# A change to a kernel

A Trainium2 kernel in raw Bass. Each change is traced through the code before it is run; then its result is given, and at the end why.

## The inputs

From the reference program:

~~~python
D_MODEL = 1024
BATCH = 1
SEQ = 256
DEPTH = 2
GRID_W = 64
CTX_LEN = 256
HEAD_DIM = 64
N_BRANCH = 4
BRANCH_W = 256
A_WIDTH = 256
NA_HEADS = 4
NA_WIN_R = 8
NA_WIN_C = 16
GQA_Q_HEADS = 4
GQA_KV_HEADS = 2
GQA_GROUP = GQA_Q_HEADS // GQA_KV_HEADS
Q_BLOCK = 128
ROPE_THETA = 10000.0
RWKV_HEADS = 4
RW = RWKV_HEADS * HEAD_DIM
LORA_W = 64
LORA_A = 64
LORA_G = 128
RW_SHIFT = 3 * RW + LORA_W + LORA_A
D_FF = 2816
NORM_EPS = 1e-6
LN_X_EPS = 64e-5
COLS_A = 3 * A_WIDTH
COLS_NA = 3 * NA_HEADS * HEAD_DIM
COLS_GQA = (GQA_Q_HEADS + 2 * GQA_KV_HEADS) * HEAD_DIM
COLS_RW = RW_SHIFT + LORA_G
D_IN = COLS_A + COLS_NA + COLS_GQA + COLS_RW
kernel_name = 'hybrid_parallel_dit_block'
_drawn_inputs = setup_inputs
def setup_inputs(seed: int = 0) -> dict:
    key = jax.random.key(seed)
    ks = iter(jax.random.split(key, 40))
    L = DEPTH
    D = D_MODEL
    def nrm(shape, scale):
        return jax.random.normal(next(ks), shape, jnp.float32) * scale
    def unif(shape, lo, hi):
        return jax.random.uniform(next(ks), shape, jnp.float32, lo, hi)
    return {
        'x': nrm((BATCH, SEQ, D), 1.0),
        'c': nrm((BATCH, D), 1.0),
        'ctx': nrm((BATCH, CTX_LEN, D), 1.0),
        'c_ctx': nrm((D,), 1.0),
        'ada_w': nrm((L, D, 6 * D), 0.5 * D ** -0.5),
        'ada_b': nrm((L, 6 * D), 0.02),
        'norm_mix_pre': 1.0 + nrm((L, D), 0.02),
        'norm_mix_post': 1.0 + nrm((L, D), 0.02),
        'norm_ffn_pre': 1.0 + nrm((L, D), 0.02),
        'norm_ffn_post': 1.0 + nrm((L, D), 0.02),
        'w_in': nrm((L, D, D_IN), D ** -0.5),
        'conv_a': nrm((L, 3, A_WIDTH), 3 ** -0.5),
        'na_bias': nrm((L, NA_HEADS, 2 * NA_WIN_R - 1, 2 * NA_WIN_C - 1), 0.1),
        'q_norm': 1.0 + nrm((L, HEAD_DIM), 0.02),
        'k_norm': 1.0 + nrm((L, HEAD_DIM), 0.02),
        'rw_mu': unif((L, 2, RW_SHIFT), 0.0, 1.0),
        'rw_w0': unif((L, 2, RW), -6.5, -1.5),
        'rw_w2': nrm((L, 2, LORA_W, RW), 0.1 * LORA_W ** -0.5),
        'rw_a0': nrm((L, 2, RW), 0.1),
        'rw_a2': nrm((L, 2, LORA_A, RW), 0.5 * LORA_A ** -0.5),
        'rw_kk': 0.85 + nrm((L, RW), 0.05),
        'rw_ka': 1.0 + nrm((L, RW), 0.05),
        'rw_rk': nrm((L, RWKV_HEADS, HEAD_DIM), 0.1),
        'rw_g2': nrm((L, LORA_G, RW), LORA_G ** -0.5),
        'rw_ln_w': 1.0 + nrm((L, RW), 0.02),
        'rw_ln_b': nrm((L, RW), 0.02),
        'w_branch': nrm((L, N_BRANCH, BRANCH_W, D), BRANCH_W ** -0.5),
        'w_gate': nrm((L, D, N_BRANCH * D), D ** -0.5),
        'b_gate': nrm((L, N_BRANCH * D), 0.02),
        'w_o': nrm((L, D, D), D ** -0.5),
        'ffn_up': nrm((L, D, 2 * D_FF), D ** -0.5),
        'ffn_conv': nrm((L, 3, 2 * D_FF), 3 ** -0.5),
        'ffn_down': nrm((L, D_FF, D), D_FF ** -0.5),
    }
def setup_inputs(seed=0):
    import zlib
    import numpy as np
    out = dict(_drawn_inputs(seed))
    spreads = {}
    factors = {'norm_mix_pre': 3.723,
     'norm_mix_post': 6.622,
     'norm_ffn_pre': 4.966,
     'norm_ffn_post': 6.781,
     'na_bias': 57.782,
     'q_norm': 33.364,
     'k_norm': 28.719,
     'rw_w2': 57.715,
     'rw_a0': 8.0,
     'rw_kk': 30.665,
     'rw_ka': 4.247,
     'rw_ln_w': 64.0,
     'rw_ln_b': 64.0,
     'b_gate': 8.0}
    for name, (base, spread) in spreads.items():
        noise = np.random.default_rng([zlib.crc32(name.encode()), seed]).standard_normal(out[name].shape)
        drawn = base * np.exp(spread * noise) if base else spread * noise
        out[name] = jnp.asarray(drawn.astype(out[name].dtype))
    for name, factor in factors.items():
        out[name] = (out[name] * factor).astype(out[name].dtype)
    return out
~~~

## The kernel

This version passes the check below. Parts that the changes do not touch are left out, as marked.

~~~python
from contextlib import ExitStack
import numpy as np
import concourse.bass as bass
from concourse import mybir
F32 = mybir.dt.float32
F32R = mybir.dt.float32r
ALU = mybir.AluOpType
ACT = mybir.ActivationFunctionType
AX = mybir.AxisListType.X
P = 128
LAYERS = 2
DM = 1024
KT = DM // P
CTX = 256
LAT = 256
T = CTX + LAT
# ... lines 17 to 21 left out
HD = 64
HEADS = 4
CH = 64
NCH = T // CH
NB = T // P
# ... lines 27 to 43 left out
SHIFTS = [6, 2, 3, 4, 5, 0, 1]
# ... lines 45 to 77 left out
NBANK = 8
def constants():
# ... lines 80 to 98 left out
    tok = np.arange(LAT)
    n_freq = HD // 4
    inv = (np.float32(10000.0) ** (-np.arange(n_freq, dtype=np.float32) / np.float32(n_freq))).astype(np.float32)
    row, col = (tok // GRID_W).astype(np.float32), (tok % GRID_W).astype(np.float32)
# ... lines 103 to 113 left out
    tiles = range(4) if l == 0 else range(2, 4)
    return [(g, h, q) for g in "BC" for pair in HEAD_PAIRS[g] for q in tiles for h in pair]
def gates_in_step(l, step):
    n = len(GATE_TILES) * 2 // len(attention_units(l))
    return GATE_TILES[n * step:n * step + n]
def modulation_jobs(blocks):
    jobs = []
    for n, b in enumerate(blocks):
        jobs.append(("mod",) + b)
# ... lines 123 to 128 stand in the diff
MOD_FIRST = [(0, n) for n in range(8)]
MOD_FIRST_ORDER = [n for q in range(4) for n in (q, 4 + q)]
MOD_BEFORE = [(0, n) for n in range(8, 24)] + [(1, n) for n in range(8)]
MOD_AFTER = [(1, n) for n in range(8, 24)]
def fill_plan():
    def chunks(l):
        return [("chunk", l, d, c) for d in range(2) for c in CHUNK_FILL[l]]
# ... lines 136 to 139 left out
    before = [("att", 0, i) for i in (4, 10, 16, 22, 28)] + chunks(0) \
        + [("gap", 0, 1)] * 2 + [("gap", 0, 2)] * 2 + [("end", 0, 0)] * 3
    after = [("gap", 1, 0), ("att", 1, 4)] + chunks(1) + [("gap", 1, 1)] * 2 + [("gap", 1, 2)] * 2
    for blocks, points in ((MOD_BEFORE, before), (MOD_AFTER, after)):
        jobs = modulation_jobs(blocks)
# ... lines 145 to 149 left out
FILL = fill_plan()
# ... lines 151 to 162 left out
def job_list():
    jobs = []
    for l in range(LAYERS):
# ... lines 166 to 172 left out
        for i in range(0, n + 2, 2):
# ... lines 174 to 183 left out
            if i >= 2:
                jobs += [("PV", l, i - 2), ("PV", l, i - 1)]
        for d in range(2):
            jobs += [(k, l, d, p) for p in range(2) for k in ("LM1", "ln")]
            jobs += [("bon", l, d, p) for p in range(2)]
            jobs += [("tok", l, d, "v", p) for p in range(2)]
            for n, z in enumerate(LEVELS):
# ... lines 191 to 205 stand in the diff
                    jobs += [("gate", l, j, i) for j in (2 * J, 2 * J + 1)]
                if (J, i) == MEAN_AT:
                    jobs += [("mean", l, p) for p in range(2)]
                jobs += [("br", l, j, i) for j in (2 * J, 2 * J + 1)]
                jobs += [(READOUT[J, i], l, p) for p in range(2) if (J, i) in READOUT]
        jobs += [("wo", l, j) for j in range(8)]
        jobs += [("ss", l, 1)] + FILL.get(("gap", l, 1), [])
        jobs += [("ss", l, 2)] + FILL.get(("gap", l, 2), [])
        for j in range(FT):
            jobs += [("up", l, j, 0), ("up", l, j, 1)]
        jobs += [("down", l, j) for j in range(8)]
        jobs += [("ss", l, 3)] + FILL.get(("end", l, 0), [])
# ... lines 218 to 227 stand in the diff
        place[name] = k
        needs[name] = {owner[k]} - {None}
        count[k] += 1
        release[name] = owner[k] = (k, count[k])
# ... lines 232 to 241 stand in the diff
        owner[k:k + n] = [release[name]] * n
        g += n
    return place, release, needs
# ... lines 245 to 248 left out
        if (l, job[2]) in MOD_FIRST or job[1:] in MOD_GAP:
# ... lines 250 to 264 left out
    for job in JOB:
# ... lines 266 to 283 left out
def build(nc, a, out):
    ctx = ExitStack()
    with ctx:
        def sb(name, shape):
            return ctx.enter_context(nc.sbuf_tensor(name, shape, F32))
        def sem(name):
            return ctx.enter_context(nc.semaphore(name))
# ... lines 291 to 293 left out
        ring = sb("ring", [P, RING, KT, SLOT_N])
        cvec = sb("cvec", [P, KT, 2])
        mod = sb("mod", [P, LAYERS, 48, 2])
        amod = sb("amod", [P, 4, 8, 2])
        omu = sb("omu", [P, 14])
        oka = sb("oka", [P, 2])
# ... lines 300 to 307 stand in the diff
        mrow = sb("mrow", [P, 2, SLOT_N])
        ps = ctx.enter_context(nc.psum_tensor("ps", [P, NBANK, 512], F32))
# ... lines 310 to 313 left out
        ctx.enter_context(nc.sbuf_tensor("arena", [P, 172 * 256], F32))
        def at(name, kb, shape, dtype=F32):
            return nc.alloc_sbuf_tensor_at(name, [P] + shape, dtype, offset=base + 1024 * kb)
        X = at("X", 0, [KT, T])
        YB = at("YB", 16, [KT, T])
# ... lines 319 to 346 left out
        def K(name, n=P):
            return con[:, CON[name]:CON[name] + n]
# ... lines 349 to 352 left out
        def view(f, o, *dims):
# ... lines 354 to 357 left out
            if len(dims) == 3:
                return v.rearrange("p (a b c) -> p a b c", a=dims[0], b=dims[1])
# ... lines 360 to 366 stand in the diff
        sbuf2 = view(Ef, 1536, 4, T)
# ... lines 368 to 374 stand in the diff
        TT = at("TT", 80, [2, NB, 2, CH])
        TN = at("TN", 84, [2, NB, 2, CH])
        XS = at("XS", 88, [2, 2, NB, CH2])
# ... lines 378 to 384 stand in the diff
        ar = by_pass("ar", 118, 32, 2, NCH, 2, CH)
        zr = by_pass("zr", 164, 40, 2, T)
# ... lines 387 to 389 left out
        G = by_pass("G", 40, 140, 2, T)
        winv = by_pass("winv", 44, 144, 2, T)
        kk = by_pass("kk", 52, 148, 2, T)
# ... lines 393 to 398 left out
        tokm = {m: view(Xf, 1024 * i, NB, 256) for i, m in enumerate("abkv")}
        toka = view(Xf, 0, 2, NCH, HD)
        siglg = at("siglg", 130, [T])
        wprev, wdec, awinv, betaw, bonus_src = sg, G, aa, t1, ksc
        def side(x):
            return slice(HD * x, HD * x + HD)
# ... lines 405 to 423 left out
        mm_done = sem("mm_done")
        bank_free = [sem(f"bank_free{i}") for i in range(NBANK)]
# ... lines 426 to 435 left out
        p_sum = sem("p_sum")
        kap_done = sem("kap_done")
# ... lines 438 to 445 stand in the diff
        acc_lo = sem("acc_lo")
        u_hi = sem("u_hi")
# ... lines 448 to 473 left out
        awinv_done = sem("awinv_done")
        scaled_k = sem("scaled_k")
        unit_k = sem("unit_k")
        rho_done = sem("rho_done")
        decay_done = sem("decay_done")
        bonus_in = sem("bonus_in")
        state_zero = sem("state_zero")
# ... lines 481 to 490 left out
        dve_chain = sem("dve_chain")
        pool_chain = sem("pool_chain")
# ... lines 493 to 499 stand in the diff
            return v.rearrange("p b y (g two n) -> p b y g two n", two=2, n=z)[:, :, :, :, 0, :]
        def done_at(name):
            return JOB[name] + 1
        def filled(eng, name):
            eng.wait_ge(mm_done, done_at(name))
            return bank(name)
        def frees(name):
            return bank_free[RELEASE[name][0]]
        def emptied(eng, name):
            eng.wait_ge(frees(name), RELEASE[name][1])
# ... lines 510 to 527 left out
        def _(sp):
            def ada_first(n):
                o = MOD_FIRST_ORDER.index(n)
                if o >= FIRST_SLOTS:
                    sp.wait_ge(mm_done, done_at(("mod", 0, MOD_FIRST_ORDER[o - FIRST_SLOTS])))
# ... lines 533 to 590 left out
        def _(pool):
# ... lines 592 to 596 left out
            def load_small(l):
                nb = a["na_bias"]
                for h in range(HEADS):
                    for half in range(2):
# ... lines 601 to 603 left out
                        pool.dma_start(bm[half * HD:(half + 1) * HD, h, :, :], src).then_inc(small_in[l], 16)
            emptied(pool, ("modt", 0, 7))
            load_small(0)
            for l in range(LAYERS):
# ... lines 608 to 635 left out
                blk = lambda v: v.rearrange("p (c t) -> p c t", c=NCH)
# ... lines 637 to 641 left out
                def rate_over_decay(d):
                    for p in range(2):
                        pool.wait_ge(decay_done, 2 * (2 * l + d) + p + 1)
                        pool.tensor_tensor(awinv[d][:, p, :], aa[d][:, p, :], winv[d][:, p, :], ALU.mult)\
                            .then_inc(awinv_done, 1)
                def receptance(d):
                    it = 2 * l + d
                    pool.wait_ge(shift_done, 7 * it + 7)
                    if d == 1:
                        pool.wait_ge(beta_done, 2 * it)
                    for p in range(2):
# ... lines 653 to 666 stand in the diff
                    pool.wait_ge(wend_done, it + 1)
                    for p in range(2):
                        pool.wait_ge(kap_done, 2 * it + p + 1)
                        if d == 1:
                            pool.wait_ge(mm_done, done_at(("tok", l, 0, "k", p)))
                        pool.tensor_tensor(blk(kapw[:, p, :]), blk(zk[d][:, p, :]), ends(p), ALU.mult).then_inc(kapw_done, 1)
                    for p in range(2):
# ... lines 674 to 679 stand in the diff
                        v = vT[d][:, p, c0:T]
                        if d == 0:
                            bo = bon[:, p, c0:T]
                            pool.tensor_tensor(bo, bo, v, ALU.mult).then_inc(bonus_done, 1)
                        else:
# ... lines 685 to 688 left out
                            pool.tensor_tensor(bo, bo, rev, ALU.add).then_inc(bonus_done, 1)
# ... lines 690 to 702 left out
                pool.wait_ge(mm_done, done_at(("PV", l, len(units) - 1)))
                pool.dma_start(g2[:, :], a["g2"][l]).then_inc(g2_in, 16)
                bonus(0)
                before_decay(1)
# ... lines 707 to 713 stand in the diff
                pool.wait_ge(shift_done, 7 * (2 * l + 1) + 7)
                pool.wait_ge(mm_done, done_at(("tok", l, 1, "k", 1)))
# ... lines 716 to 721 left out
                pool.wait_ge(mm_done, done_at(("y23", l, 1, 1)))
                for x in range(2):
                    pool.wait_ge(gate_saved[x], 16 * 8 * (l + 1))
                for J in range(4):
                    if J >= 2:
                        pool.wait_ge(mm_done, done_at(("br", l, 2 * J - 3, 3)))
# ... lines 728 to 742 left out
                for j in range(FT):
                    pool.wait_ge(silu_done, l * FT + j + 1)
                    u = CU[:, j % 2, c0:c1]
                    pool.tensor_tensor(u, u, (rs, rt)[j % 2][:, c0:c1], ALU.mult).then_inc(u_ready, 1)
# ... lines 747 to 751 left out
        def _(act):
            links = [0]
            def link(ins):
                links[0] += 1
                ins.then_inc(act_chain, 1)
# ... lines 757 to 782 left out
            def fill(point):
                for job in FILL.get(point, []):
                    if job[0] == "mod":
                        s = filled(act, job)
                        n = MOD_NO[job[1:]]
                        if n >= 2:
                            act.wait_ge(mm_done, done_at(("modt",) + rows[n % 2]))
                        rows[n % 2] = job[1:]
                        act.activation(mrow[:, n % 2, :], s[:, 0:SLOT_N], ACT.Copy).then_inc(frees(job), 1)
            rows = [None, None]
            def norm_finish(l, k, src, dst):
# ... lines 794 to 798 left out
                for i in range(KT + 1):
                    if i < KT:
                        act.wait_ge(h_half, 8 * no + i + 1)
                        for s in ss:
                            v = src[:, i, 256 * s:256 * s + 256]
                            ins = act.activation(v, v, ACT.Identity, bias=mod[:, l, shift + i, s:s + 1],
                                                 scale=amod[:, k, i, s:s + 1])
# ... lines 806 to 819 left out
            def first_rows(i):
                act.wait_ge(first_gain, i // 2 + 1)
                act.wait_ge(h_half, i + 1)
                for x in range(2):
                    v = Z[:, i, 256 * x:256 * x + 256]
                    ins = act.activation(v, v, ACT.Identity, bias=mod[:, 0, i, x:x + 1], scale=amod[:, 0, i, x:x + 1])
# ... lines 826 to 838 left out
            for l in range(LAYERS):
# ... lines 840 to 896 left out
                def low_rank(d, p):
# ... lines 898 to 904 left out
                    act.activation(ksc[d][:, p, :], aa[d][:, p, :], ACT.Identity, bias=oka[:, p:p + 1],
                                   scale=hka[:, p:p + 1]).then_inc(kscale_done, 1)
# ... lines 907 to 914 left out
                def key_logs(d):
                    act.preload_act_table_set(ROOT_TABLE)
                    for p in range(2):
                        emptied(act, ("kss", l, d, p))
                        act.activation(t1[d][:, p, :], t1[d][:, p, :], ACT.Ln).then_inc(klog_done, 1)
# ... lines 920 to 986 left out
                for d in range(2):
                    it = 2 * l + d
                    def token_major(m, p):
                        s = filled(act, ("tok", l, d, m, p))
                        act.activation(tokm[m][:, :, 128 * p:128 * p + 128], s.rearrange("p (b n) -> p b n", b=NB),
                                       ACT.Copy).then_inc(frees(("tok", l, d, m, p)), 1)
# ... lines 993 to 1005 left out
                    for n, z in enumerate(LEVELS):
                        for p in range(2):
                            transposed(z, p)
                        for job in LEVEL_EXTRA(l, d, n):
# ... lines 1010 to 1012 left out
                            elif job[0] == "ta":
                                s = filled(act, job)
                                for y in range(2):
                                    ins = act.activation(toka[side(y), p, :, :].rearrange("p c n -> p (c n)"), s[side(y), y, :],
                                                         ACT.Copy)
                                ins.then_inc(frees(job), 1)
# ... lines 1019 to 1022 left out
                            elif job[0] == "al":
                                if p == 0:
                                    act.wait_ge(kap_done, 2 * it + 2)
                                    act.wait_ge(awinv_done, 2 * it + 2)
# ... lines 1027 to 1034 left out
                        if d == 0 and n == 4:
                            emptied(act, ("z", l, Z_G))
                            act.activation(siglg[:, c0:c1], Z[:, Z_G, c0:c1], ACT.Tanh, scale=0.5).then_inc(lg_tanh, 1)
                            act.wait_ge(rho_done, 2 * it + 2)
                            act.wait_ge(wend_done, it + 1)
                            for n in range(4, 7):
                                shift_copy(1, n)
                    for p in range(2):
# ... lines 1043 to 1059 stand in the diff
                            decay(1, c - 2)
                    for p in range(2 if d == 0 else 0):
                        s = filled(act, ("y1", l, d, p))
                        for y in range(2):
                            ins = act.activation(YB[side(y), 6 + p, c0:T], s[side(y), y, c0:T], ACT.Copy)
                        ins.then_inc(frees(("y1", l, d, p)), 1)
# ... lines 1066 to 1083 left out
                for J in range(4):
# ... lines 1085 to 1104 left out
                    for j in (2 * J, 2 * J + 1):
                        act.wait_ge(gated, added(l, j, GATE_ORDER[3]))
                        act.activation(AR[:, 0, j, c0:c1], ACC[:, j, c0:c1], ACT.Copy).then_inc(acc_hi, 1)
# ... lines 1108 to 1154 left out
        def _(dve):
# ... lines 1156 to 1171 left out
            def fill(point):
                for job in FILL.get(point, []):
                    if job[0] == "modt":
                        _, l, n = job
                        s = filled(dve, job)
                        b = vc(l, "ada_b", 2 * n, 2).unsqueeze(2).to_broadcast([P, 2, 2])
                        dve.tensor_tensor(mod[:, l, 2 * n:2 * n + 2, :], s[:, 0:4].rearrange("p (a s) -> p a s", a=2),
                                          b, ALU.add).then_inc(frees(job), 1)
            def gains(l, ks):
# ... lines 1181 to 1183 left out
                for k in ks:
                    m, g = ((8, "mix_pre"), (16, "mix_post"), (32, "ffn_pre"), (40, "ffn_post"))[k]
                    gb = vc(l, g, 0, 8).unsqueeze(2).to_broadcast([P, 8, 2])
                    if k % 2 == 0:
                        ins = dve.scalar_tensor_tensor(amod[:, k, :, :], mod[:, l, m:m + 8, :], 1.0, gb,
                                                       ALU.add, ALU.mult)
                    else:
                        ins = dve.tensor_tensor(amod[:, k, :, :], mod[:, l, m:m + 8, :], gb, ALU.mult)
# ... lines 1192 to 1247 left out
            for l in range(LAYERS):
# ... lines 1249 to 1347 left out
                def unit_keys(d, p):
                    it = 2 * l + d
                    dve.wait_ge(kroot_done, 2 * it + p + 1)
                    dve.scalar_tensor_tensor(kk[d][:, p, :], kk[d][:, p, :], KK_SCALE, t1[d][:, p, :],
                                             ALU.mult, ALU.mult).then_inc(unit_k, 1)
                def alpha(d, p):
                    it = 2 * l + d
                    dve.wait_ge(unit_k, 2 * it + p + 1)
                    dve.wait_ge(decay_done, 2 * it + p + 1)
                    dve.tensor_tensor(ar[d][:, p, :, 0, :], blk(kk[d][:, p, :]), blk(wprev[d][:, p, :]), ALU.mult)
                def beta(d, p):
                    it = 2 * l + d
                    dve.wait_ge(awinv_done, 2 * it + p + 1)
                    dve.tensor_tensor(kk[d][:, p, :], kk[d][:, p, :], awinv[d][:, p, :], ALU.mult).then_inc(beta_done, 1)
# ... lines 1362 to 1431 left out
                for d in range(2):
                    it = 2 * l + d
                    def masked(name, LM, p):
# ... lines 1435 to 1439 left out
                        b0 = 2 * l
# ... lines 1441 to 1449 left out
                    for p in range(2):
# ... lines 1451 to 1453 left out
                        dve.tensor_tensor(t, s, square_mask("m1"), ALU.mult).then_inc(frees(("ln", l, d, p)), 1)
                        emptied(dve, ("ln", l, d, p))
                        dve.tensor_tensor(t, square_mask("eye"), t, ALU.subtract).then_inc(t_done, 1)
                    for n, z in enumerate(LEVELS):
                        for p in range(2):
                            s = filled(dve, ("sx", l, d, z, p))[:, :, 0:NB * CH2].rearrange("p x (b n) -> p x b n", b=NB)
                            dve.tensor_tensor(XS[:, p, :, :, :], s, half_mask(f"m{z}"), ALU.mult)\
                               .then_inc(frees(("sx", l, d, z, p)), 1)
# ... lines 1462 to 1469 left out
                        for p in range(2):
# ... lines 1471 to 1476 left out
                            dve.tensor_tensor(t, t, s, ALU.subtract).then_inc(frees(("sy", l, d, z, p)), 1)
# ... lines 1478 to 1487 left out
                                bonus_terms(1, p)
                    for p in range(2):
# ... lines 1490 to 1521 stand in the diff
                    if d == 1:
                        split_until(half_no(("gate", l, 0, GATE_ORDER[0])) + SPLIT)
                    def out_time(v):
                        return v.rearrange("p (s t) -> p s t", t=256)[:, :, ::-1]
                    for p in range(2):
                        if d == 1:
                            s = filled(dve, ("y1", l, d, p))
                            emptied(dve, ("y23", l, 0, p))
                            for y in range(2):
                                v = YB[side(y), 6 + p, c0:T].rearrange("p (s t) -> p s t", t=256)
                                ins = dve.tensor_tensor(v, v, out_time(s[side(y), y, c0:T]), ALU.add)
                            ins.then_inc(frees(("y1", l, d, p)), 1)
                    for p in range(2):
# ... lines 1535 to 1539 left out
                        dve.tensor_tensor(v, v, s, ALU.add).then_inc(frees(("y23", l, d, p)), 1)
# ... lines 1541 to 1554 left out
                for J in range(4):
                    for i in GATE_ORDER:
                        if (J, i) == MEAN_AT:
                            centred()
                        for j in (2 * J, 2 * J + 1):
# ... lines 1560 to 1571 left out
                            if i != GATE_ORDER[0]:
                                dve.tensor_tensor(o, o, gt, ALU.add).then_inc(gated, 1)
# ... lines 1574 to 1626 left out
        def _(pe):
            def job(name, ahead=0):
                g = JOB[name]
                assert g == count[0] + ahead, (name, g, count[0])
                for k, n in sorted(NEEDS[name]):
                    pe.wait_ge(bank_free[k], n)
                return bank(name)
            count = [0]
            def done(ins):
                count[0] += 1
                ins.then_inc(mm_done, 1)
# ... lines 1638 to 1686 left out
            def fill(point, kind=None):
                for name in FILL.get(point, []):
                    if kind not in (None, name[0]):
                        continue
                    if name[0] == "mod":
                        if name[1:] in MOD_FIRST:
                            n = MOD_FIRST_ORDER.index(name[2])
                            pe.wait_ge(ada_in[n % FIRST_SLOTS], 16 * (n // FIRST_SLOTS + 1))
                            w = ada[:, n % FIRST_SLOTS, :, :]
                        elif name[1:] in MOD_GAP:
                            n = MOD_GAP.index(name[1:])
                            pe.wait_ge(gap_in[n % 2], 16 * (n // 2 + 1))
                            w = gapbuf[:, n % 2, :, :]
                        else:
                            w = weights(("ada",) + name[1:])
                        o = job(name)
                        for k in range(KT):
                            g = k % STRIPS
                            last = pe.matmul(o[STRIP * g:STRIP * g + STRIP, 0:SLOT_N], cpad[:, k, :], w[:, k, :],
                                             start=(k < STRIPS), stop=(k >= KT - STRIPS))
                    else:
                        pe.wait_ge(const_early, 16)
                        emptied(pe, ("mod",) + name[1:])
                        o = job(name)
                        row = mrow[:, MOD_NO[name[1:]] % 2, :]
                        for x in range(2):
                            last = pe.matmul(o[:, 2 * x:2 * x + 2], row[:, P * x:P * x + P], K("fold", 2),
                                             start=True, stop=True)
                    done(last)
# ... lines 1716 to 1746 left out
            for l in range(LAYERS):
# ... lines 1748 to 1840 left out
                for d in range(2):
# ... lines 1842 to 1847 left out
                    def corners():
                        return [(c // 2, c % 2, y) for c in range(NCH) for y in range(2)]
# ... lines 1850 to 1880 left out
                    for n, z in enumerate(LEVELS):
# ... lines 1882 to 1895 left out
                        for extra in LEVEL_EXTRA(l, d, n):
# ... lines 1897 to 1915 left out
                            elif extra[0] == "xv":
# ... lines 1917 to 1923 left out
                                done(last)
                        for p in range(2):
                            emptied(pe, ("sx", l, d, z, p))
                            emptied(pe, ("tt", l, d, z, p))
                            o = job(("sy", l, d, z, p))
                            for b, x, y in corners():
# ... lines 1930 to 1940 stand in the diff
                            last = pe.matmul(o[side(x), y, CH * b:CH * b + CH], TT[side(y), p, b, x, :],
# ... lines 1942 to 1998 stand in the diff
                            at_b = b if d == 0 else 2 * (b // 2) + 1 - b % 2
                            dst = slice(CH * at_b, CH * at_b + CH)
                            for y in range(2):
                                h = 2 * p + y
                                pe.matmul(o[side(y), x, dst], tokm["v"][side(x), b, HD * h:HD * h + HD],
                                          LM2[side(x), h, b, CH:2 * CH], start=True, stop=False)
# ... lines 2005 to 2064 left out
def kernel(x, c, ctx, c_ctx, ada_w, ada_b, norm_mix_pre, norm_mix_post, norm_ffn_pre, norm_ffn_post,
# ... lines 2066 to 2091 left out
    ins, aps = {}, {}
    for n in IN_NAMES:
        v = np.ascontiguousarray(np.asarray(arrays[n]))
        ins["in_" + n] = v
        aps[n] = nc.dram_tensor("in_" + n, v.shape, mybir.dt.from_np(v.dtype), kind="ExternalInput").ap()
# ... lines 2097 to 2100 left out
~~~

## The check

Each version is built for the chip and then run in the instruction-level simulator with its race detector on. The run must end, and the outputs must be finite and agree with the reference within bounds. A version can fail by a data race, a semaphore race, a deadlock, NaN or inf, wrong values, a read of memory that it has not written, or a refusal by the build. The simulator fills memory that was never written with NaN and refuses most reads of bytes that still belong to an earlier tile. The race detector takes semaphore waits and drains, with what follows from them, as order. Queue order serves between TensorE's matmuls and transposes, except in the row-tile case below; on another engine it does not order a compute instruction's write after an earlier compute instruction's read, whatever the distance. It also counts as data races, when nothing orders them, two engines on one PSUM bank and 32-partition quadrant, reads included; two matmuls from different row tiles of one tiling mode into one bank and quadrant; and two Pool instructions in which different Q7 cores both read or both write the same 16 partitions, the cores being counted from each operand's start partition. A wait on an engine's compute instruction covers its earlier compute instructions. Most reads of SBUF or PSUM bytes last written under another tensor's name are refused, padding included.

## Change 1, to the kernel above

~~~diff
--- before.py
+++ after.py
@@ -123,6 +123,7 @@
         if n:
             jobs.append(("modt",) + blocks[n - 1])
     return jobs + [("modt",) + blocks[-1]]
+AT_STEP = (1, 2)
 CHUNK_FILL = {0: range(1, 7), 1: range(1, 6)}
 PREP_STEP = {0: dict(shift=1, key=3, low0=5, low1=6, rest=8, decay=10, root=11, keys=10, pair0=12, pair1=13),
              1: dict(shift=0, key=1, low0=2, low1=3, rest=4, decay=5, root=6, keys=5, pair0=6, pair1=7)}
@@ -191,15 +192,15 @@
                 jobs += [(k, l, d, z, p) for k in ("sx", "tt") for p in range(2)]
                 jobs += LEVEL_EXTRA(l, d, n)
                 jobs += [("sy", l, d, z, p) for p in range(2)]
+            jobs += [("kv", l, d)]
             jobs += [("tt", l, d, 2 * LEVELS[-1], p) for p in range(2)]
-            jobs += [(k, l, d, p) for k in ("u0", "at") for p in range(2)]
-            for c in range(NCH):
-                extra = FILL.get(("chunk", l, d, c), [])
-                if c:
-                    jobs += [("cu", l, d, c)] + [j for j in extra if j[0] == "mod"]
-                if c < NCH - 1:
-                    jobs += [("ch", l, d, c)] + [j for j in extra if j[0] == "modt"]
-            jobs += [(k, l, d, p) for k in ("y1", "y23") for p in range(2)]
+            jobs += [(k, l, d, p) for p in range(2) for k in ("a2", "u0")]
+            jobs += [("mt", l, d, p) for p in range(2)] + [("nc", l, d)]
+            for c in range(1, NCH - 1):
+                jobs += [("st", l, d, c)] + FILL.get(("chunk", l, d, c), [])
+                if c in AT_STEP:
+                    jobs += [("at", l, d, AT_STEP.index(c))]
+            jobs += [(k, l, d, p) for k in ("cu", "y1", "y23") for p in range(2)]
         for J in range(4):
             for i in GATE_ORDER:
                 if i not in GATE_EARLY:
@@ -218,10 +219,13 @@
     return {name: g for g, name in enumerate(jobs)}
 JOB = job_list()
 MOD_NO = {job[1:]: n for n, job in enumerate(j for j in JOB if j[0] == "mod")}
-PAIRED = {"LM1", "LM2", "ln", "sx", "sy", "xv", "u0", "ta", "at", "cu", "y1", "y23"}
+PAIRED = {"LM1", "LM2", "ln", "sx", "sy", "xv", "u0", "ta", "at", "a2", "kv", "mt", "cu", "y1", "y23"}
+IN_KV = {"nc", "st"}
+KV_LAST = {("kv", l, d): ("st", l, d, NCH - 2) for l in range(LAYERS) for d in range(2)}
 def bank_plan():
     place, release, needs = {}, {}, {}
     owner, count, g = [None] * NBANK, [0] * NBANK, 0
+    kept, until = (), -1
     early = list(JOB)[:JOB["z", 0, Z_ORDER[0]]]
     for name in early:
         k = NBANK - 2 + JOB[name] % 2
@@ -232,10 +236,17 @@
     for name in JOB:
         if name in place:
             continue
+        if name[0] in IN_KV:
+            place[name], needs[name] = place[("kv",) + name[1:3]], set()
+            continue
         n = 2 if name[0] in PAIRED else 1
         g += g % n
+        while JOB[name] < until and g % NBANK in kept:
+            g += n
         k = g % NBANK
         place[name] = k
+        if name in KV_LAST:
+            kept, until = (k, k + 1), JOB[KV_LAST[name]]
         needs[name] = {owner[x] for x in range(k, k + n)} - {None}
         count[k] += 1
         release[name] = (k, count[k])
@@ -300,8 +311,8 @@
         hka = sb("hka", [P, 2])
         hwa = sb("hwa", [P, 8])
         eps = sb("eps", [P, 2])
-        rs = sb("rs", [P, T])
-        rt = sb("rt", [P, T])
+        rst = sb("rst", [P, 2, T])
+        rs, rt = rst[:, 0, :], rst[:, 1, :]
         wendt = sb("wendt", [P, 4 * NCH])
         stat = sb("stat", [P, 3, 4])
         cpad = sb("cpad", [P, KT, STRIP])
@@ -360,7 +371,7 @@
             if len(dims) == 4:
                 return v.rearrange("p (a b c d) -> p a b c d", a=dims[0], b=dims[1], c=dims[2])
             return v
-        held = rs[:, :].rearrange("p (b a n) -> p b a n", b=4, a=2)
+        tok_a = rst[:, :, :].rearrange("p x (b h) -> p (x b) h", b=2)
         wend = [wendt[:, 2 * NCH * d:2 * NCH * d + 2 * NCH].rearrange("p (a c) -> p a c", a=2) for d in range(2)]
         vB = view(Ef, 0, 4, 256)
         vC = view(Ef, 1024, 4, 128)
@@ -368,7 +379,8 @@
         qtmp = YB[:, 6, :]
         qsq = [YB[:, 6, :], YB[:, 7, :], YB[:, 5, :]]
         qroot = [rs, rt, YB[:, 4, :]]
-        nu = at("nu", 164, [NB, 2, P])
+        nu = at("nu", 84, [NB, 2, P])
+        step = at("step", 164, [2, NCH, HD])
         state = at("state", 112, [NCH, 2, HD])
         bon = bm[:, :, :, :].rearrange("p h r c -> p (h r c)")[:, 0:2 * T].rearrange("p (a t) -> p a t", a=2)
         g2 = bm[:, :, :, :].rearrange("p h r c -> p (h r c)")[:, 2 * T:2 * T + 256]
@@ -378,7 +390,6 @@
         XV = at("XV", 92, [2, 2, NB, CH])
         LM1 = at("LM1", 96, [HEADS, NB, 2 * CH])
         LM2 = at("LM2", 104, [HEADS, NB, 2 * CH])
-        U0 = at("U0", 84, [NB, 2, 2, HD])
         AT = at("AT", 88, [2, T])
         def by_pass(name, first, second, *shape):
             return [at(f"{name}{d}", kb, list(shape)) for d, kb in enumerate((first, second))]
@@ -438,8 +449,8 @@
         kapw_done = sem("kapw_done")
         betaw_done = sem("betaw_done")
         wend_done = sem("wend_done")
-        nu_done = sem("nu_done")
-        held_done = sem("held_done")
+        state_made = sem("state_made")
+        diag_done = sem("diag_done")
         beta_done = sem("beta_done")
         bonus_done = sem("bonus_done")
         acc_hi = sem("acc_hi")
@@ -493,7 +504,7 @@
         stored = sem("stored")
         def bank(name):
             k = PLACE[name]
-            return ps[:, k:k + 2, :] if name[0] in PAIRED else ps[:, k, :]
+            return ps[:, k:k + 2, :] if name[0] in PAIRED | IN_KV else ps[:, k, :]
         def even_blocks(v, z):
             if len(v.shape) == 2:
                 return v.rearrange("p (g two n) -> p g two n", two=2, n=z)[:, :, 0, :]
@@ -653,14 +664,6 @@
                         pool.wait_ge(decay_done, 2 * it + p + 1)
                         pool.tensor_tensor(ar[d][:, p, c0 // CH:, 1, :], blk(zr[d][:, p, :])[:, c0 // CH:],
                                            blk(wdec[d][:, p, :])[:, c0 // CH:], ALU.mult).then_inc(rho_done, 1)
-                def removal_keys(d):
-                    it = 2 * l + d
-                    for p in range(2):
-                        pool.wait_ge(unit_k, 2 * it + p + 1)
-                        pool.wait_ge(decay_done, 2 * it + p + 1)
-                        pool.tensor_tensor(ar[d][:, p, :, 0, :], blk(kk[d][:, p, :]), blk(wprev[d][:, p, :]), ALU.mult)
-                        pool.wait_ge(awinv_done, 2 * it + p + 1)
-                        pool.tensor_tensor(kk[d][:, p, :], kk[d][:, p, :], awinv[d][:, p, :], ALU.mult).then_inc(beta_done, 1)
                 def to_chunk_end(d):
                     it = 2 * l + d
                     ends = lambda p: wend[d][:, p, :].unsqueeze(2).to_broadcast([P, NCH, CH])
@@ -674,6 +677,12 @@
                         pool.wait_ge(beta_done, 2 * it + p + 1)
                         pool.tensor_tensor(blk(betaw[d][:, p, :]), blk(kk[d][:, p, :]), ends(p), ALU.mult)\
                             .then_inc(betaw_done, 1)
+                    pool.wait_ge(rho_done, 2 * it + 2)
+                    if it:
+                        pool.wait_ge(mm_done, done_at(("st", l - 1 + d, 1 - d, NCH - 2)))
+                    for p in range(2):
+                        pool.tensor_tensor(step[:, p, :, :], K("eye", CH).unsqueeze(1).to_broadcast([P, NCH, CH]), ends(p),
+                                           ALU.mult).then_inc(diag_done, 1)
                 def bonus(d):
                     for p in range(2):
                         emptied(pool, ("bon", l, d, p))
@@ -707,7 +716,6 @@
                 pool.wait_ge(lg_tanh, l + 1)
                 pool.tensor_scalar(siglg[:, c0:c1], siglg[:, c0:c1], 1.0, 0.5, ALU.add, ALU.mult).then_inc(lg_done, 1)
                 rate_over_decay(1)
-                removal_keys(1)
                 receptance(1)
                 to_chunk_end(1)
                 bonus(1)
@@ -1043,17 +1051,18 @@
                         transposed(2 * LEVELS[-1], p)
                     for p in range(2):
                         s = filled(act, ("u0", l, d, p))[:, :, 0:256].rearrange("p y (b n) -> p y b n", b=NB)
-                        act.activation(U0[:, :, :, p, :].rearrange("p b y n -> p y b n"), s, ACT.Copy)\
+                        act.activation(nu[:, :, :, HD * p:HD * p + HD].rearrange("p b y n -> p y b n"), s, ACT.Copy, scale=-1.0)\
                            .then_inc(frees(("u0", l, d, p)), 1)
-                    for p in range(2):
-                        s = filled(act, ("at", l, d, p))
-                        for y in range(2):
-                            ins = act.activation(AT[side(y), p, :], s[side(y), y, :], ACT.Copy)
-                        ins.then_inc(frees(("at", l, d, p)), 1)
-                    for c in range(NCH):
+                    if d == 0:
+                        key_logs(1)
+                    for c in range(1, NCH - 1):
                         fill(("chunk", l, d, c))
-                        if d == 0 and c == 0:
-                            key_logs(1)
+                        if c in AT_STEP:
+                            p = AT_STEP.index(c)
+                            s = filled(act, ("at", l, d, p))
+                            for y in range(2):
+                                ins = act.activation(AT[side(y), p, :], s[side(y), y, :], ACT.Copy)
+                            ins.then_inc(frees(("at", l, d, p)), 1)
                         if d == 0 and c == 1:
                             key_roots(1)
                         if d == 0 and c in (2, 3):
@@ -1490,32 +1499,33 @@
                         emptied(dve, ("tok", l, d, "b", p))
                     dve.memset(state[:, 0, :, :], 0.0).then_inc(state_zero, 1)
                     for p in range(2):
+                        s = filled(dve, ("a2", l, d, p))[:, :, 0:256].rearrange("p y (b n) -> p b y n", b=NB)
+                        dve.tensor_copy(tok_a[:, :, P * p:P * p + P].rearrange("p b (y n) -> p b y n", y=2), s)\
+                           .then_inc(frees(("a2", l, d, p)), 1)
+                    for p in range(2):
+                        m = step[:, p, :, :].rearrange("p (b x) n -> p x b n", x=2)
+                        s = filled(dve, ("mt", l, d, p))[:, :, 0:256].rearrange("p x (b n) -> p x b n", b=NB)
+                        dve.wait_ge(diag_done, 2 * it + p + 1)
+                        dve.tensor_tensor(m, m, s, ALU.subtract).then_inc(frees(("mt", l, d, p)), 1)
+                    for c in range(NCH - 1):
+                        s = filled(dve, ("st", l, d, c) if c else ("nc", l, d))[:, c % 2, P * (c // 2):P * (c // 2) + P]
+                        last = c == NCH - 2
+                        dve.tensor_copy(state[:, c + 1, :, :].rearrange("p a n -> p (a n)"), s).then_inc(frees(("kv", l, d)) if last else state_made, 1)
+                        if d == 0 and c in (2, 3):
+                            unit_keys(1, c - 2)
+                        if d == 0 and c in (4, 5):
+                            alpha(1, c - 4)
+                        if c:
+                            fill(("chunk", l, d, c))
+                    b0 = 2 * l
+                    for p in range(2):
                         emptied(dve, ("u0", l, d, p))
-                    for c in range(NCH):
-                        q, b = side(c % 2), c // 2
-                        drop = U0[q, b, :, :, :].rearrange("p y a n -> p y (a n)")
-                        if c == 0:
-                            dve.tensor_scalar(nu[q, b, :, :], drop, -1.0, None, ALU.mult).then_inc(nu_done, 1)
-                        else:
-                            s = filled(dve, ("cu", l, d, c))
-                            dve.scalar_tensor_tensor(nu[q, b, :, :], s[q, :, 0:P], -1.0, drop, ALU.mult, ALU.subtract)\
-                               .then_inc(frees(("cu", l, d, c)), 1)
-                        if c < NCH - 1:
-                            new = state[:, c + 1, :, :]
-                            if c:
-                                w = wend[d][:, :, c].unsqueeze(2).to_broadcast([P, 2, HD])
-                                emptied(dve, ("ch", l, d, c - 1))
-                                dve.tensor_tensor(held[:, c % 4, :, :], state[:, c, :, :], w, ALU.mult).then_inc(held_done, 1)
-                                if d == 0 and c in (2, 3):
-                                    unit_keys(1, c - 2)
-                            s = filled(dve, ("ch", l, d, c))[:, 0:P].rearrange("p (a n) -> p a n", a=2)
-                            if c == 0:
-                                dve.tensor_copy(new, s).then_inc(frees(("ch", l, d, c)), 1)
-                            else:
-                                dve.wait_ge(held_done, (NCH - 2) * it + c)
-                                dve.tensor_tensor(new, s, held[:, c % 4, :, :], ALU.add).then_inc(frees(("ch", l, d, c)), 1)
-                        fill(("chunk", l, d, c))
+                        v = nu[:, b0:, :, HD * p:HD * p + HD].rearrange("p b y n -> p y b n")
+                        s = filled(dve, ("cu", l, d, p))[:, :, 0:256].rearrange("p y (b n) -> p y b n", b=NB)[:, :, b0:, :]
+                        dve.tensor_tensor(v, v, s, ALU.subtract).then_inc(frees(("cu", l, d, p)), 1)
                     if d == 0:
+                        for p in range(2):
+                            beta(1, p)
                         for p in range(2):
                             kappa(1, p)
                         chunk_ends(1)
@@ -1930,11 +1940,34 @@
                                 last = pe.matmul(o[side(x), y, CH2 * b:CH2 * b + CH2], TT[side(y), p, b, x, :],
                                                  XS[side(y), p, x, b, :], start=True, stop=True)
                             done(last)
+                    pairs = [(p, y) for p in range(2) for y in range(2)]
+                    def heads_of(p, y):
+                        return slice(P * p + HD * y, P * p + HD * y + HD)
+                    def in_kv(o, c, p, y):
+                        at_c = P * (c // 2) + HD * p
+                        return o[side(y), c % 2, at_c:at_c + HD]
+                    for m in "kb":
+                        for p in range(2):
+                            emptied(pe, ("tok", l, d, m, p))
+                    o = job(("kv", l, d))
+                    for c in range(NCH - 1):
+                        b, x = c // 2, c % 2
+                        for p, y in pairs:
+                            hs = heads_of(p, y)
+                            last = pe.matmul(in_kv(o, c, p, y), tokm["k"][side(x), b, hs], tokm["v"][side(x), b, hs],
+                                             start=(c < 2 and p == 0), stop=False, skip_group_check=True)
+                    done(last)
                     for p in range(2):
                         emptied(pe, ("sy", l, d, LEVELS[-1], p))
                         transposed(2 * LEVELS[-1], p)
                     for p in range(2):
                         emptied(pe, ("tt", l, d, 2 * LEVELS[-1], p))
+                        emptied(pe, ("ta", l, d, p))
+                        o = job(("a2", l, d, p))
+                        for b, x, y in corners():
+                            last = pe.matmul(o[side(x), y, HD * b:HD * b + HD], TT[side(y), p, b, x, :],
+                                             toka[side(y), p, 2 * b + x, :], start=True, stop=True)
+                        done(last)
                         emptied(pe, ("xv", l, d, p))
                         o = job(("u0", l, d, p))
                         for b, x, y in corners():
@@ -1942,57 +1975,63 @@
                                              XV[side(y), p, x, b, :], start=True, stop=True)
                         done(last)
                     for p in range(2):
-                        emptied(pe, ("ta", l, d, p))
-                        o = job(("at", l, d, p))
+                        emptied(pe, ("a2", l, d, p))
+                        o = job(("mt", l, d, p))
+                        for c in range(NCH):
+                            b, x = c // 2, c % 2
+                            for y in range(2):
+                                hs = heads_of(p, y)
+                                last = pe.matmul(o[side(y), x, HD * b:HD * b + HD], tok_a[side(x), b, hs], tokm["b"][side(x), b, hs],
+                                                 start=True, stop=True)
+                        done(last)
+                    for p in range(2):
+                        emptied(pe, ("u0", l, d, p))
+                    o = job(("nc", l, d))
+                    for c in range(NCH - 1):
+                        b, x = c // 2, c % 2
+                        for p, y in pairs:
+                            last = pe.matmul(in_kv(o, c, p, y), tokm["b"][side(x), b, heads_of(p, y)],
+                                             nu[side(x), b, y, HD * p:HD * p + HD], start=False, stop=(c == 0),
+                                             skip_group_check=True)
+                    done(last)
+                    for p in range(2):
+                        emptied(pe, ("mt", l, d, p))
+                    for c in range(1, NCH - 1):
+                        pe.wait_ge(state_made, (NCH - 2) * it + c)
+                        o = job(("st", l, d, c))
+                        for p, y in pairs:
+                            last = pe.matmul(in_kv(o, c, p, y), step[side(y), p, c, :], state[side(y), c, p, :],
+                                             start=False, stop=True, skip_group_check=True)
+                        done(last)
+                        fill(("chunk", l, d, c))
+                        if c in AT_STEP:
+                            p = AT_STEP.index(c)
+                            o = job(("at", l, d, p))
+                            for b, x, y in corners():
+                                cc = 2 * b + x
+                                last = pe.matmul(o[side(y), y, CH * cc:CH * cc + CH], toka[side(y), p, cc, :],
+                                                 TT[side(y), p, b, x, :], start=True, stop=True)
+                            done(last)
+                    emptied(pe, ("kv", l, d))
+                    pe.wait_ge(state_zero, it + 1)
+                    for p in range(2):
+                        emptied(pe, ("at", l, d, p))
+                        o = job(("cu", l, d, p))
                         for b, x, y in corners():
                             c = 2 * b + x
-                            last = pe.matmul(o[side(y), y, CH * c:CH * c + CH], toka[side(y), p, c, :],
-                                             TT[side(y), p, b, x, :], start=True, stop=True)
+                            if b >= 2 * l:
+                                last = pe.matmul(o[side(x), y, HD * b:HD * b + HD], AT[side(y), p, CH * c:CH * c + CH],
+                                                 state[side(y), c, p, :], start=True, stop=True)
                         done(last)
-                    for m in "kb":
-                        for p in range(2):
-                            emptied(pe, ("tok", l, d, m, p))
-                    pairs = [(p, y) for p in range(2) for y in range(2)]
-                    for c in range(NCH):
-                        b, x = c // 2, c % 2
-                        if c:
-                            if c == 1:
-                                for p in range(2):
-                                    emptied(pe, ("at", l, d, p))
-                            emptied(pe, ("ch", l, d, c - 1))
-                            o = job(("cu", l, d, c))
-                            for p, y in pairs:
-                                last = pe.matmul(o[side(x), y, HD * p:HD * p + HD], AT[side(y), p, CH * c:CH * c + CH],
-                                                 state[side(y), c, p, :], start=True, stop=True)
-                            done(last)
-                            fill(("chunk", l, d, c), "mod")
-                        if c < NCH - 1:
-                            o = job(("ch", l, d, c))
-                            for p, y in pairs:
-                                hs = slice(P * p + HD * y, P * p + HD * y + HD)
-                                pe.matmul(o[side(y), HD * p:HD * p + HD], tokm["k"][side(x), b, hs], tokm["v"][side(x), b, hs],
-                                          start=(p == 0), stop=False, skip_group_check=True)
-                            if c:
-                                emptied(pe, ("cu", l, d, c))
-                            else:
-                                pe.wait_ge(nu_done, it + 1)
-                            for p, y in pairs:
-                                hs = slice(P * p + HD * y, P * p + HD * y + HD)
-                                last = pe.matmul(o[side(y), HD * p:HD * p + HD], tokm["b"][side(x), b, hs],
-                                                 nu[side(x), b, y, HD * p:HD * p + HD], start=False, stop=(p == 1),
-                                                 skip_group_check=True)
-                            done(last)
-                            fill(("chunk", l, d, c), "modt")
                     read = [(c, y) for c in range(NCH // 2 * l, NCH) for y in range(2)]
-                    pe.wait_ge(state_zero, it + 1)
                     for p in range(2):
                         o = job(("y1", l, d, p))
                         for c, y in read:
                             last = pe.matmul(o[side(y), y, CH * c:CH * c + CH], state[side(y), c, p, :], ar[d][side(y), p, c, 1, :],
                                              start=True, stop=True)
                         done(last)
-                    emptied(pe, ("cu", l, d, NCH - 1))
-                    for p in range(2):
+                    for p in range(2):
+                        emptied(pe, ("cu", l, d, p))
                         o = job(("y23", l, d, p))
                         for c in range(NCH // 2 * l, NCH):
                             b, x = c // 2, c % 2
~~~

### Trace

1. The hunks in diff order.
 - AT_STEP is added.
 - The job list drops "ch" and per-chunk "cu"; it adds kv, a2, mt, nc and st(1..6), with "at" after steps 1 and 2 and a paired "cu".
 - The bank plan adds IN_KV and keeps the kv pair out of circulation until st(6).
 - `rs`/`rt` become slices of `rst`; `held` becomes `tok_a`, over both halves.
 - `nu` moves from 164 to 84 KB, `step` takes 164, U0 goes.
 - Semaphores state_made and diag_done replace nu_done and held_done.
 - Pool loses removal_keys and gains the diagonal `step`.
 - ACT writes `nu` from u0 with scale -1; key_logs moves ahead of the loop.
 - DVE copies a2, subtracts mt, copies states, subtracts cu, and does alpha(1) and beta(1).
 - PE follows the new job order.

2. Does PE issue in JOB order, as `assert g == count[0] + ahead` demands? The list is kv, tt0, tt1, a2_0, u0_0, a2_1, u0_1, mt0, mt1, nc, st1, fill, at0, st2, fill, at1, st3..st6 with fills, cu0, cu1, y1, y23. PE issues kv, the transposes, a2/u0 per p, mt, nc, then `st`, `fill(("chunk", l, d, c))`, `at`, then cu, y1, y23. These are equal.

3. Can the kept pair be taken? With kv at K, `while JOB[name] < until and g % NBANK in kept: g += n` gives tt to K+2 and K+3, a2_0 to K+4, u0_0 to K+6, a2_1 back to K+2 (K skipped), u0_1 to K+4, mt0 to K+6, mt1 to K+2. A fill after st6 has an index above `until` and may take K, but its need is release[kv]. DVE makes that at copy c=6, which waits only on st6. The waits also unwind: a2_1 needs tt freed by ACT, u0_1 needs a2_0 freed by DVE, mt0 needs u0_0 freed by ACT. DVE takes a2 before mt and ACT takes tt before u0. No cycle.

4. Accumulation in the kv pair. `in_kv` is bank c%2, columns 128*(c//2)+64p; c=6 gives bank 0, columns 384 to 511. `start=(c < 2 and p == 0)` clears each bank once per y half; later columns find clear bits, overwrite and set them. As the Trainium skill's PSUM page states, a first_mm clears bits over the bank and written quadrants only. It comes first in each bank × half, so no partial sum is lost. nc and st then add.

5. Row tiles. kv and nc contract `side(x)` into bank x: one row tile per bank. st contracts `side(y)` into bank c%2, so st(1) at y=0 uses row tile 0 where nc used row tile 1. Is that ordered? st(1) waits state_made, whose copy c=0 waited for nc's mm_done. Ordered. a2, u0 and cu use bank y with row tile y; mt uses bank x with row tile x; at uses bank y with row tile y.

6. state_made per pass: copies c=0..5 increment, six; c=6 increments the kv bank. PE waits `(NCH - 2) * it + c`: st(1) at it=0 needs 1, st(6) needs 6, st(1) at it=3 needs 19. Only DVE increments. Copy c-1 has finished with the bank before st(c) writes, so PE and DVE never meet there.

7. Algebra. u0 = TT.T@XV and a2 = TT.T@toka, token-major. mt = tok_a.T@b, and step = diag(wend) − AᵀB serves as lhsT, giving (diag(wend) − BᵀA)S. nc adds B.T@(−u0), kv adds K.T@V. That equals the old state update with nu = −(A S) − u0. State 0 is zero, so state 1 is the raw content. cu then makes nu = −u0 − A S. At l=1 only b=2,3 are written in cu, and DVE reads `b0:` with b0=2.

8. Shapes of `tok_a`: [P,2,512] becomes [P,4,256], and heads_of(p,y) = 128p+64y matches `(y n)` at P*p. Its DVE rewrite in pass 1 waits for a2(l,1), later on PE than mt(l,0). `step` needs the identity repeated in both halves: does `K("eye", CH)` give that? The definition is left out, but `dve.tensor_tensor(t, square_mask("eye"), t, ALU.subtract)` forms a 64-wide identity per half from the mask of that name, which fits.

9. `step` at 164..168 KB lies on zr[0]. receptance(0) reads zr[0]; Pool waits `rho_done, 2 * it + 2` before writing. Reuse waits for st(l-1+d, 1-d, 6): d=1 gives (l,0), d=0 gives (l-1,1), both right. DVE subtracts after diag_done, and PE waits for mt emptied. Another reader of zr[0], in bonus_terms, is left out; kap_done and wend_done are also awaited first.

10. `nu` at 84..88 KB takes U0's bytes over TN. ACT writes it after u0, behind the last transposes on PE. It now lives until y23. The next TN write is DVE's at ln of pass 1, and mm_done there exceeds y23(l,0). DVE's in-place cu subtraction follows cu, hence nc's read. What uses 84 KB after pass 1 is left out; Pool's printed gate phase waits on y23(l,1,1).

11. Removed Pool work. alpha(1,p) reads kk[1], beta(1,p) overwrites it on the same engine. Does anything beyond queue order separate them? alpha(1,1) is issued at c=5; copy c=6 follows and frees kv; PE's `emptied(pe, ("kv", l, d))` precedes cu; DVE waits on cu before beta. The chain closes it. alpha writes ar[1] at 32..40 KB with DVE waits instead of Pool's; nc's completion covers the earlier PE readers, though the owners of those bytes in pass 0 are left out.

12. Deadlock across engines. beta(1) needs Pool's rate_over_decay(1), which needs ACT's decay at c=2,3; ACT needs at0 and at1 at c=1,2, and PE needs copies 0 and 1. unit_keys at DVE c=2 needs key_roots at ACT c=1. Pool's step wait for st(l,0,6) stands behind kap_done(1), itself after DVE's loop. Everything moves forward.

13. Early reads of tokm: kv waits on k and b; v is consumed earlier by xv. toka is read until at1, while `tokm["v"]`, also in X, is read until y23. `at` waits on nothing new, since a2 already waited on ta. PE waits for state_zero before cu reads state 0.

14. Operands: every DVE subtraction that the change adds has one PSUM input and one SBUF input; Pool touches only SBUF; PSUM outputs are fp32.

15. Weighing: no printed line fails. The riskiest new access is DVE's in-place beta(1) after alpha(1), closed by the kv-to-cu wait chain. Unseen owners of 32 KB and 84 KB leave some doubt. The forecast is that the version should pass.

Verdict before the run: it passes the check (chance of passing: 75 in 100).

### Result

The version passed the check. It also gave the right result on a Trainium2 chip.

## Why change 1 passed

A near version failed with a data race:

~~~text
PsumBankConflict: PSUM bank conflict (core 0): PE WRITE(ps) and the earlier PE WRITE(ps) both use PSUM bank 6, partitions 0-31, and nothing orders them: the earlier instruction is PE instruction #1897 and engine PE is only synchronized with PE instructions through #1896. PSUM collision: two Tensor Engine matmuls from different row tiles (stationary operands at SBUF partitions 0 and 64, tiling mode 64x64) write the same PSUM bank quadrant (partitions 0-63 and 0-63) without ordering. The PE array runs different row tiles of one tiling mode concurrently; on trn2 this is NRT error 1004 (PSUM_COLLISION) at 4 or more fp32 columns per matmul and silently wrong sums at 1-2 columns.
[cut]
~~~

From that version to this one (the hunks that bear on the fault; one other is left out):

~~~diff
--- before.py
+++ after.py
@@ -220,5 +220,5 @@
 JOB = job_list()
 MOD_NO = {job[1:]: n for n, job in enumerate(j for j in JOB if j[0] == "mod")}
-PAIRED = {"LM1", "LM2", "ln", "sx", "sy", "xv", "u0", "ta", "at", "a2", "kv", "cu", "y1", "y23"}
+PAIRED = {"LM1", "LM2", "ln", "sx", "sy", "xv", "u0", "ta", "at", "a2", "kv", "mt", "cu", "y1", "y23"}
 IN_KV = {"nc", "st"}
 KV_LAST = {("kv", l, d): ("st", l, d, NCH - 2) for l in range(LAYERS) for d in range(2)}
@@ -1503,12 +1504,12 @@
                            .then_inc(frees(("a2", l, d, p)), 1)
                     for p in range(2):
-                        m = step[:, p, 1:NCH - 1, :]
-                        s = filled(dve, ("mt", l, d, p)).rearrange("p (c n) -> p c n", c=NCH)[:, 1:NCH - 1, :]
+                        m = step[:, p, :, :].rearrange("p (b x) n -> p x b n", x=2)
+                        s = filled(dve, ("mt", l, d, p))[:, :, 0:256].rearrange("p x (b n) -> p x b n", b=NB)
                         dve.wait_ge(diag_done, 2 * it + p + 1)
                         dve.tensor_tensor(m, m, s, ALU.subtract).then_inc(frees(("mt", l, d, p)), 1)
                     for c in range(NCH - 1):
-                        s = filled(dve, ("st", l, d, c) if c else ("nc", l, d))[:, :, HD * c:HD * c + HD]
+                        s = filled(dve, ("st", l, d, c) if c else ("nc", l, d))[:, c % 2, P * (c // 2):P * (c // 2) + P]
                         last = c == NCH - 2
-                        dve.tensor_copy(state[:, c + 1, :, :], s).then_inc(frees(("kv", l, d)) if last else state_made, 1)
+                        dve.tensor_copy(state[:, c + 1, :, :].rearrange("p a n -> p (a n)"), s).then_inc(frees(("kv", l, d)) if last else state_made, 1)
                         if d == 0 and c in (2, 3):
                             unit_keys(1, c - 2)
@@ -1943,4 +1944,7 @@
                     def heads_of(p, y):
                         return slice(P * p + HD * y, P * p + HD * y + HD)
+                    def in_kv(o, c, p, y):
+                        at_c = P * (c // 2) + HD * p
+                        return o[side(y), c % 2, at_c:at_c + HD]
                     for m in "kb":
                         for p in range(2):
@@ -1951,6 +1955,6 @@
                         for p, y in pairs:
                             hs = heads_of(p, y)
-                            last = pe.matmul(o[side(y), p, HD * c:HD * c + HD], tokm["k"][side(x), b, hs], tokm["v"][side(x), b, hs],
-                                             start=(c == 0), stop=False, skip_group_check=True)
+                            last = pe.matmul(in_kv(o, c, p, y), tokm["k"][side(x), b, hs], tokm["v"][side(x), b, hs],
+                                             start=(c < 2 and p == 0), stop=False, skip_group_check=True)
                     done(last)
                     for p in range(2):
@@ -1974,9 +1978,9 @@
                         emptied(pe, ("a2", l, d, p))
                         o = job(("mt", l, d, p))
-                        for c in range(1, NCH - 1):
+                        for c in range(NCH):
                             b, x = c // 2, c % 2
                             for y in range(2):
                                 hs = heads_of(p, y)
-                                last = pe.matmul(o[side(y), HD * c:HD * c + HD], tok_a[side(x), b, hs], tokm["b"][side(x), b, hs],
+                                last = pe.matmul(o[side(y), x, HD * b:HD * b + HD], tok_a[side(x), b, hs], tokm["b"][side(x), b, hs],
                                                  start=True, stop=True)
                         done(last)
@@ -1987,5 +1991,5 @@
                         b, x = c // 2, c % 2
                         for p, y in pairs:
-                            last = pe.matmul(o[side(y), p, HD * c:HD * c + HD], tokm["b"][side(x), b, heads_of(p, y)],
+                            last = pe.matmul(in_kv(o, c, p, y), tokm["b"][side(x), b, heads_of(p, y)],
                                              nu[side(x), b, y, HD * p:HD * p + HD], start=False, stop=(c == 0),
                                              skip_group_check=True)
@@ -1997,5 +2001,5 @@
                         o = job(("st", l, d, c))
                         for p, y in pairs:
-                            last = pe.matmul(o[side(y), p, HD * c:HD * c + HD], step[side(y), p, c, :], state[side(y), c, p, :],
+                            last = pe.matmul(in_kv(o, c, p, y), step[side(y), p, c, :], state[side(y), c, p, :],
                                              start=False, stop=True, skip_group_check=True)
                         done(last)
~~~

The easiest place to break was PE's own row tiles. The kv and nc matmuls contract `side(x)`, stationary rows 0 or 64 by chunk parity, and write `side(y)`. `in_kv` returns `o[side(y), c % 2, at_c:at_c + HD]`, so bank and row tile follow the same parity, x = c % 2; mt likewise writes `o[side(y), x, ...]`. Each bank then sees one row tile within a kv, nc or mt job. st changes to row tile `side(y)`, but `pe.wait_ge(state_made, (NCH - 2) * it + c)` puts it after a DVE copy that waited for nc.

The near version wrote `o[side(y), p, HD * c:HD * c + HD]` with `tokm["k"][side(x)]`. Chunks 0 and 1 at p=0, y=0 thus wrote partitions 0-63 of one bank from stationary partitions 0 and 64 with no wait between. That fits the message's partitions 0-63 and mode 64x64; the message names bank 6 but not the job. kv is likely, since it runs first; mt, in one unpaired bank, and nc had the same fault. The rule comes from the message and from the Trainium skill's PSUM page: different row tiles may not access one bank at the same time. The near version was not run on a chip.

The trace in hindsight. The forecast was right. Step 5 decided it: it pairs bank and row tile for kv, nc, mt, a2, u0, cu and at, and finds the `state_made` wait before st. Step 15 ranks beta(1) after alpha(1) as riskiest; the near run shows the row tiles as the place that broke. Recounted: six state_made increments per pass, 19 for st(1) at it=3, columns 384 to 511 for c=6, `ar` 8 KB at 32..40.

Steps 8, 9, 10, 11 and 13 lean partly on left-out lines: the `eye` layout, the bonus_terms reader of zr[0], the TN writer, the earlier users of 32 KB, what uses 84 KB after pass 1, and the xv waits. The pass settles these doubts for the checker; the chip run gave the right result.

To carry over. When a rewrite moves several small matmuls into shared PSUM banks, tabulate for each its stationary start partition, tiling mode, bank and output quadrants; two row tiles of one tiling mode in one bank and quadrant need a wait or an explicit drain between them, or a bank index that follows the row tile.
